# A change to a kernel

A Trainium2 kernel in Tile for eight cores. Each change is traced through the code before it is run; then its result is given, and at the end why.

## The inputs

From the reference program:

~~~python
D_MODEL = 1024
BATCH = 1
SEQ = 512
DEPTH = 1
NSA_HEADS = 8
NSA_KV_HEADS = 2
NSA_GROUP = NSA_HEADS // NSA_KV_HEADS
NSA_HEAD_DIM = 128
CMP_BLOCK = 32
CMP_STRIDE = 16
CMP_HIDDEN = 256
SEL_BLOCK = 64
SEL_TOPK = 16
WINDOW = 512
NSA_Q_BLOCK = 64
MLA_HEADS = 8
MLA_Q_RANK = 384
MLA_KV_RANK = 256
MLA_NOPE_DIM = 128
MLA_ROPE_DIM = 64
MLA_QK_DIM = MLA_NOPE_DIM + MLA_ROPE_DIM
MLA_V_DIM = 128
MLA_Q_BLOCK = 128
D_FF = 2816
CONV_WIDTH = 3
ROPE_THETA = 10000.0
NORM_EPS = 1e-6
NEG_INF = -1e30
SEL_FORCE = 1e9
W_NSA_Q = NSA_HEADS * NSA_HEAD_DIM
W_NSA_KV = NSA_KV_HEADS * NSA_HEAD_DIM
IN_SPLITS = (W_NSA_Q,
             W_NSA_KV, W_NSA_KV,
             W_NSA_KV, W_NSA_KV,
             W_NSA_KV, W_NSA_KV,
             3 * NSA_HEADS,
             MLA_Q_RANK, MLA_KV_RANK,
             MLA_ROPE_DIM,
             2 * D_MODEL)
IN_WIDTH = sum(IN_SPLITS)
IN_OFFSETS = tuple(int(v) for v in np.cumsum(IN_SPLITS)[:-1])
~~~

The reference program's inputs, by name, type and shape, before any split over the cores:

~~~text
x: bfloat16 [1, 512, 1024]
c: bfloat16 [1, 1024]
w_ada: bfloat16 [1, 1024, 6144]
b_ada: bfloat16 [1, 6144]
attn_norm: bfloat16 [1, 1024]
ffn_norm: bfloat16 [1, 1024]
w_in: bfloat16 [1, 1024, 5336]
nsa_q_norm: bfloat16 [1, 128]
nsa_kc_norm: bfloat16 [1, 128]
nsa_ks_norm: bfloat16 [1, 128]
nsa_kw_norm: bfloat16 [1, 128]
cmp_k_pe: bfloat16 [1, 32, 128]
cmp_k_w1: bfloat16 [1, 4096, 256]
cmp_k_w2: bfloat16 [1, 256, 128]
cmp_v_pe: bfloat16 [1, 32, 128]
cmp_v_w1: bfloat16 [1, 4096, 256]
cmp_v_w2: bfloat16 [1, 256, 128]
mla_cq_norm: bfloat16 [1, 384]
mla_ckv_norm: bfloat16 [1, 256]
w_uq: bfloat16 [1, 384, 1536]
w_ukv: bfloat16 [1, 256, 2048]
mla_q_norm: bfloat16 [1, 192]
mla_k_norm: bfloat16 [1, 192]
w_o: bfloat16 [1, 1024, 1024]
w_up: bfloat16 [1, 1024, 5632]
w_conv: bfloat16 [1, 3, 5632]
b_conv: bfloat16 [1, 5632]
w_down: bfloat16 [1, 2816, 1024]
~~~

## The kernel

This version passes the check below. Parts that the changes do not touch are left out, as marked.

~~~python
import numpy as np
import ml_dtypes
from concourse import bass, mybir
from concourse.kernels.custom_comms.mesh import tile_mesh_einops_device
BF = mybir.dt.bfloat16
F32 = mybir.dt.float32
HF = mybir.dt.float16
A = mybir.AluOpType
AF = mybir.ActivationFunctionType
AX = mybir.AxisListType
G = [list(range(8))]
EPS = 1e-6
NEG = -1e30
ds = bass.ds
def input_shard_spec():
    r = ("core_a", "core_b", "hbm")
    return {
        "c": (None, r),
        "w_ada": (None, r, None),
        "cmp_k_w1": (None, r, None),
        "cmp_v_w1": (None, r, None),
        "cmp_k_pe": (None, r, None),
        "cmp_v_pe": (None, r, None),
    }
def _consts():
# ... lines 26 to 42 left out
    for r in range(8):
        m = 1.0 if r < 4 else 0.0
        cc[r] = np.array([m, 1.0 - m, 1.0 / 384 if r < 4 else 1.0 / 256, -m], np.float32)
    ms = np.zeros((8, 2, 128), np.float16)
    for r in range(8):
        ms[r, 0 if r < 4 else 1] = 1.0
    return cb, ch, cs, cc, ms
def kernel(tc, ins, outs):
    nc = tc.nc
    V, S, P, T, Y = nc.vector, nc.scalar, nc.gpsimd, nc.tensor, nc.sync
# ... lines 53 to 63 left out
    def gather(dst, src, pat, stream=None):
        tile_mesh_einops_device(tc, dst, src, repeat=pat, replica_groups=G, stream=stream)
    def exchange(dst, src, pat, stream=None):
        tile_mesh_einops_device(tc, dst, src, rearrange=pat, replica_groups=G, stream=stream)
    with tc.sbuf_pool(name="sb", bufs=1) as sb, tc.sbuf_pool(name="wk", bufs=4) as wk, \
            tc.psum_pool(name="ps", bufs=2) as ps:
        def st(shape, dt, name, tag=None):
            return sb.tile(shape, dt, name=name, tag=tag or name)
        def wf(shape, dt=F32):
            return wk.tile(shape, dt, name="wf", tag="wf", bufs=2)
        def wb(shape, dt=HF):
            return wk.tile(shape, dt, name="wb", tag="wb", bufs=12)
        def tiny(n):
            return wk.tile([128, n], F32, name="tiny", tag="tiny", bufs=12)
        def sc4():
            return ps.tile([128, 512], F32, name="sc4", tag="sc4", bufs=4)
        def pt(shape, dt=HF):
            return ps.tile(shape, dt, name="pt", tag="pt")
        def po():
            return ps.tile([128, 512], F32, name="po", tag="po")
# ... lines 84 to 95 left out
        VT = st([77, 128], BF, "VT")
# ... lines 97 to 104 left out
        def load_gain(nm):
            n = ins[nm].shape[1]
            Y.dma_start(out=gr[:, goff[nm]:goff[nm] + n], in_=ins[nm][0:1, :])
# ... lines 108 to 138 left out
        def load_mid():
            V.tensor_copy(w1[0:1, 0, 0, 0:1], kvs[0:1, 0, 0, 0, 0:1])
            for kd, nm in enumerate(("cmp_k_w1", "cmp_v_w1")):
                Y.dma_start(out=w1[:, kd], in_=ins[nm][0].rearrange("(l p) n -> p l n", p=128))
            Y.dma_start(out=wukv[:], in_=ins["w_ukv"][0].rearrange("(a p) n -> p a n", p=128)[:, :, ds(pid * 256, 256)])
            Y.dma_start(out=wuq[:], in_=ins["w_uq"][0].rearrange("(a p) n -> p a n", p=128)[:, :, ds(pid * 192, 192)])
# ... lines 145 to 158 left out
        def load_late():
            for h in range(8):
                Y.dma_start(out=wadB[:, 512 * h:512 * h + 512], in_=ins["w_ada"][0][:, 2048 + 512 * h:2560 + 512 * h])
# ... lines 162 to 178 left out
        def filler(n, gate, w=512):
            fp = po()
            for _ in range(n):
                T.matmul(fp[:, 0:w], lhsT=gate, rhs=dum[:, 0:w], start=True, stop=True)
        def rsqrt(dst, ss, inv, n=1):
            V.tensor_scalar(dst, ss, inv, EPS, op0=A.mult, op1=A.add)
            P.tensor_tensor(dst, dst, nhalf[0:dst.shape[0], 0:n], op=A.pow)
        E = mybir.EngineType
        manual = tc.manual_schedule(engines={E.PE, E.DVE, E.Activation, E.SP})
        manual.__enter__()
        sc_t = st([128, 1], F32, "sc_t")
        S.activation(sc_t[:], cT[:], AF.Tanh, scale=0.5)
# ... lines 191 to 194 left out
        def mod_cols(wada, n, dst):
            mp = po()
            for i in range(n):
                T.matmul(mp[:, i:i + 1], lhsT=wada[:, i * 128:(i + 1) * 128], rhs=sc[:], start=True, stop=True)
            V.tensor_copy(dst, mp[:, 0:n])
# ... lines 200 to 212 left out
        for hf in range(2):
# ... lines 214 to 216 left out
            if hf == 0:
                V.tensor_copy(xT[:, 0:4, :], xt_ps[:])
            else:
                S.copy(xT[:, 4:8, :], xt_ps[:])
        xsrc = st([128, 4, 128], HF, "xsrc")
# ... lines 222 to 245 left out
        def rope64(out, x, cos, sin):
            n = x.shape[1]
            r1 = wb([128, n, 2, 64])
            r2 = wb([128, n, 2, 64])
            xm = x.rearrange("p n h d -> p (n h) d")
            V.tensor_tensor(r1[:].rearrange("p n h d -> p (n h) d"), xm, cos, op=A.mult)
            V.tensor_tensor(r2[:].rearrange("p n h d -> p (n h) d"), xm, sin, op=A.mult)
            V.tensor_tensor(out[:, :, 0, :], r1[:, :, 0, :], r2[:, :, 1, :], op=A.subtract)
            V.tensor_tensor(out[:, :, 1, :], r1[:, :, 1, :], r2[:, :, 0, :], op=A.add)
        def h4(t_):
            return t_.rearrange("p n (h d) -> p n h d", h=2)
# ... lines 257 to 268 left out
        GS = st([128, 128], HF, "GS")
# ... lines 270 to 304 left out
        def hmod(k):
            src = hTa[:, 4 * (k // 4):4 * (k // 4) + 4, k % 4, :]
            if k not in (2, 4, 6):
                V.tensor_scalar(hM[:, k], src, Aa[:, k:k + 1], Ba[:, k:k + 1], op0=A.mult, op1=A.add)
            else:
                S.activation(hM[:, k], src, AF.Identity, scale=Aa[:, k:k + 1], bias=Ba[:, k:k + 1])
        lss = st([128, 2], F32, "lss")
# ... lines 312 to 324 left out
        def q_mm(tp):
            qa = sc4()
            for u in range(2):
                for i, k in enumerate(korder):
                    T.matmul(qa[:, 131 * u:131 * u + 131], lhsT=hM[:, k, 2 * tp + u, :], rhs=wq[:, k, 0:131], start=(i == 0), stop=(i == 7))
            qpss[tp] = qa
        def bg_mm(tp):
            bg_ps = sc4()
            for u in range(2):
                for k in range(8):
                    T.matmul(bg_ps[:, 256 * u:256 * u + 256], lhsT=hM[:, k, 2 * tp + u, :], rhs=wqb[:, k, :], start=(k == 0), stop=(k == 7))
            S.activation(th[:, 2 * tp:2 * tp + 2, :], bg_ps[:].rearrange("p (a b) -> p a b", a=2), AF.Tanh, scale=0.5)
# ... lines 337 to 361 left out
        def q_tr(tp, qb):
            ts = slice(2 * tp, 2 * tp + 2)
            qt_ps = pt([128, 2, 128])
            for u in range(2):
                T.transpose(qt_ps[:, u, :], qb[:, u, :], identh)
            V.tensor_copy(qT[:, ts, :], qt_ps[:])
# ... lines 368 to 402 left out
        GK = st([128, 128], HF, "GK")
# ... lines 404 to 422 left out
        def u_scores(t, b):
            Sp = sc4()
            n = 128 * t
            if b < 2:
                ops = [(qT[:, t, :], kvR[:, 4 * b:4 * b + 4, 0, :])]
            else:
                ops = [(mN[:, 0, t, :], mN[:, 1]), (mR[:, 0, t, :], mR[:, 1])]
            last = len(ops) - 1
            if t > 0:
                for i, (l_, r_) in enumerate(ops):
                    T.matmul(Sp[:, 0:n], lhsT=l_, rhs=r_[:, 0:t, :], start=(i == 0), stop=(i == last))
            T.matmul(Sp[:, n:n + 128], lhsT=ident, rhs=mneg, start=True, stop=False)
            for i, (l_, r_) in enumerate(ops):
                T.matmul(Sp[:, n:n + 128], lhsT=l_, rhs=r_[:, t, :], start=False, stop=(i == last))
            state[t, b] = Sp
        def u_exp(t, b):
            n = 128 * (t + 1)
            Sp = state[t, b]
            V.tensor_reduce(nmx[:, t, b:b + 1], Sp[:, 0:n], axis=AX.X, op=A.max, negate=True)
            Pb = wk.tile([128, 512], HF, name="Pb", tag="Pb", bufs=4)
            S.activation(Pb[:, 0:n], Sp[:, 0:n], AF.Exp, scale=1.0, bias=nmx[:, t, b:b + 1],
                         accum_out=sums[:, t, b:b + 1])
            state[t, b] = Pb
        def u_scale(t, b):
            n = 128 * (t + 1)
            Pb = state[t, b]
            mul = tg3[:, t, 1 + b:2 + b] if b < 2 else 2.0
            V.reciprocal(sums[:, t, b:b + 1], sums[:, t, b:b + 1])
            V.tensor_scalar(Pb[:, 0:n], Pb[:, 0:n], sums[:, t, b:b + 1], mul, op0=A.mult, op1=A.mult)
        def u_tr(t, b):
            Pb = state[t, b]
            tp = pt([128, 4, 128])
            for i in range(t + 1):
                T.transpose(tp[:, i, :], Pb[:, i * 128:(i + 1) * 128], identh)
            PT = st([128, t + 1, 128], HF, "PT%d%d" % (t, b))
            if b == 1:
                S.copy(PT[:], tp[:, 0:t + 1, :])
            else:
                V.tensor_copy(PT[:], tp[:, 0:t + 1, :])
            state[t, b] = PT
        osrc = st([128, 2, 4, 2, 128], HF, "osrc")
        nosync = mybir.DependencyInfo(mybir.DependencyClass.NoSync, mybir.DependencyReason.DATA)
        def u_pv(t):
            O = po()
            for b in range(2):
                for i in range(t + 1):
                    T.matmul(O[:, 0:128], lhsT=state[t, b][:, i, :], rhs=kvR[:, 4 * b + i, 1, :], start=(b == 0 and i == 0), stop=False)
            last = T.matmul(O[:, 0:128], lhsT=PcT[:, t, :], rhs=vcc[:], start=False, stop=True)
            for i in range(t + 1):
                m_ = T.matmul(O[:, 128:256], lhsT=state[t, 2][:, i, :], rhs=mV[:, i, :], start=(i == 0), stop=(i == t))
                if i == 0:
                    tc.add_manual_dep(m_.ins, last.ins.name, nosync, reason="one open group per bank")
            ab = wb([128, 256])
            V.scalar_tensor_tensor(ab[:], th[:, t, :], 1.0, O[:, 0:256], op0=A.add, op1=A.mult)
            state[t, 3] = ab
        def u_out(t):
            ab = state[t, 3]
            ot = po()
            T.matmul(ot[:, 0:128], lhsT=ab[:, 0:128], rhs=identh, start=True, stop=False)
            T.matmul(ot[:, 0:128], lhsT=ab[:, 128:256], rhs=identh, start=False, stop=True)
            S.activation(osrc[:, t // 2, :, t % 2, :], ot[:, 0:128].unsqueeze(1).to_broadcast([128, 4, 128]), AF.Copy, scale=0.25)
# ... lines 484 to 504 left out
        def m_sq(tp):
            ts = slice(2 * tp, 2 * tp + 2)
            mq_, mk_, mvp = mst[tp]
            for i, src in ((1, mk_), (0, mq_)):
                for u in range(2):
                    S.activation(junk[:, 0:192], src[:, u, :], AF.Square, accum_out=mss[:, 2 * tp + u, i:i + 1])
            V.tensor_scalar(mss[:, ts, 1], mss[:, ts, 1], 1.0 / 192, EPS, op0=A.mult, op1=A.add)
            V.tensor_scalar(mss[:, ts, 0], mss[:, ts, 0], 192.0 * EPS, None, op0=A.add)
            m2 = mss[:, ts, :].rearrange("p a b -> p (a b)")
            P.tensor_tensor(m2, m2, nhalf[:, 0:4], op=A.pow)
            S.copy(mV[:, ts, :], mvp[:, 0:256].rearrange("p (a b) -> p a b", a=2))
        def m_ev(tp):
            ts = slice(2 * tp, 2 * tp + 2)
            mq_, mk_, mvp = mst[tp]
            mb = wk.tile([128, 2, 384], HF, name="mb", tag="mb", bufs=2)
            mx = wb([128, 2, 2, 64])
            for u in range(2):
                t = 2 * tp + u
                V.scalar_tensor_tensor(mx[:, u, 1, :], mk_[:, u, 128:192], mss[:, t, 1:2], gb[:, 576:640], op0=A.mult, op1=A.mult)
                V.scalar_tensor_tensor(mx[:, u, 0, :], mq_[:, u, 128:192], mss[:, t, 0:1], gb[:, 384:448], op0=A.mult, op1=A.mult)
            r1 = wb([128, 2, 4, 32])
            r2 = wb([128, 2, 4, 32])
            cos = cs[:, ts, 128:160].unsqueeze(2).to_broadcast([128, 2, 4, 32])
            sin = cs[:, ts, 160:192].unsqueeze(2).to_broadcast([128, 2, 4, 32])
            xm = mx[:].rearrange("p u i (h d) -> p u (i h) d", h=2)
            V.tensor_tensor(r1[:], xm, cos, op=A.mult)
            V.tensor_tensor(r2[:], xm, sin, op=A.mult)
            r1v = r1[:].rearrange("p u (i h) d -> p u i h d", h=2)
            r2v = r2[:].rearrange("p u (i h) d -> p u i h d", h=2)
            ov = mb[:, :, 256:384].rearrange("p u (i h d) -> p u i h d", i=2, h=2)
            V.tensor_tensor(ov[:, :, :, 0, :], r1v[:, :, :, 0, :], r2v[:, :, :, 1, :], op=A.subtract)
            V.tensor_tensor(ov[:, :, :, 1, :], r1v[:, :, :, 1, :], r2v[:, :, :, 0, :], op=A.add)
            for u in range(2):
                t = 2 * tp + u
                V.scalar_tensor_tensor(mb[:, u, 128:256], mk_[:, u, 0:128], mss[:, t, 1:2], GK[:], op0=A.mult, op1=A.mult)
            V.tensor_tensor(mb[:, :, 0:128], mq_[:, :, 0:128], mss[:, ts, 0:1].to_broadcast([128, 2, 128]), op=A.mult)
            mst[tp] = mb
        def m_tr(tp):
            ts = slice(2 * tp, 2 * tp + 2)
            mb = mst[tp]
            mt = pt([128, 2, 4, 128])
            for u in range(2):
                T.transpose(mt[:, u, 0, :], mb[:, u, 0:128], identh)
                T.transpose(mt[:, u, 1, :], mb[:, u, 128:256], identh)
                T.transpose(mt[0:64, u, 2, :], mb[:, u, 256:320], identh)
                T.transpose(mt[0:64, u, 3, :], mb[:, u, 320:384], identh)
            (V.tensor_copy if tp == 0 else S.copy)(mN[:, :, ts, :].rearrange("p a b c -> p b a c"), mt[:, :, 0:2, :])
            (V.tensor_copy if tp == 0 else S.copy)(mR[:, :, ts, :].rearrange("p a b c -> p b a c"), mt[0:64, :, 2:4, :])
        hid = st([128, 4, 31], HF, "hid")
        kcs = st([31, 1], F32, "kcs")
# ... lines 555 to 565 left out
            zpe = st([128, 4], F32, "zpe")
            V.tensor_copy(zpe[:], zp[:, 124:128])
            z = st([128, 4, 31], F32, "z")
            V.tensor_tensor(z[:], zp[:, 0:124].rearrange("p (a b) -> p a b", a=4), zpe[:].unsqueeze(2).to_broadcast([128, 4, 31]), op=A.add)
            zt = st([128, 4, 31], F32, "zt")
            S.activation(zt[:], z[:], AF.Tanh, scale=0.5)
            cst["z"] = (z, zt)
        def c_2():
            z, zt = cst["z"]
            V.tensor_scalar(zt[:], zt[:], 0.5, 0.5, op0=A.mult, op1=A.add)
            V.tensor_tensor(hid[:], zt[:], z[:], op=A.mult)
            kc_ps = po()
            for kd in range(2):
                for hf in range(2):
                    T.matmul(kc_ps[0:31, kd * 128:(kd + 1) * 128], lhsT=hid[:, kd * 2 + hf, :], rhs=w2[:, kd, hf, :],
                             start=(hf == 0), stop=(hf == 1))
            S.activation(junk[0:31, 0:128], kc_ps[0:31, 0:128], AF.Square, accum_out=kcs[:])
            S.copy(vcc[:], kc_ps[0:31, 128:256])
            cst["kc"] = kc_ps
        def c_3():
            kc_ps = cst["kc"]
            rsqrt(kcs[:], kcs[:], 1.0 / 128)
            kcb = st([31, 128], HF, "kcb")
            V.scalar_tensor_tensor(kcb[:], kc_ps[0:31, 0:128], kcs[:], gb[0:31, 128:256], op0=A.mult, op1=A.mult)
            cst["kcb"] = kcb
        def c_4():
            kct_ps = pt([128, 31])
            T.transpose(kct_ps[:, 0:31], cst["kcb"][:], identh[0:31, 0:31])
            V.tensor_copy(kcT[:], kct_ps[:, 0:31])
        Pc = st([128, 4, 31], HF, "Pc")
        cnm = st([128, 4], F32, "cnm")
        def c_5a(h):
            Sc = po()
            for t in (2 * h, 2 * h + 1):
                T.matmul(Sc[:, t * 31:(t + 1) * 31], lhsT=ident, rhs=cmask[:, t * 31:(t + 1) * 31], start=True, stop=False)
                T.matmul(Sc[:, t * 31:(t + 1) * 31], lhsT=qT[:, t, :], rhs=kcT[:], start=False, stop=True)
            cst["sc", h] = Sc
        def c_5b(h):
            Sc = cst["sc", h]
            ts = slice(2 * h, 2 * h + 2)
            V.tensor_reduce(cnm[:, ts], Sc[:, 62 * h:62 * h + 62].rearrange("p (t n) -> p t n", t=2), axis=AX.X, op=A.max, negate=True)
            V.tensor_scalar(cnm[:, ts], cnm[:, ts], 1e29, None, op0=A.min)
            for t in (2 * h, 2 * h + 1):
                S.activation(Pc[:, t, :], Sc[:, t * 31:(t + 1) * 31], AF.Exp, scale=1.0, bias=cnm[:, t:t + 1],
                             accum_out=sums[:, t, 3:4])
        cfc = st([128, 4], F32, "cfc")
        def c_6a(h):
            ts = slice(2 * h, 2 * h + 2)
            V.tensor_scalar(cfc[:, ts], sums[:, ts, 3], 1e-30, None, op0=A.max)
            V.reciprocal(cfc[:, ts], cfc[:, ts])
            V.tensor_tensor(cfc[:, ts], tg3[:, ts, 0], cfc[:, ts], op=A.mult)
            V.tensor_tensor(Pc[:, ts], Pc[:, ts], cfc[:, ts].unsqueeze(2).to_broadcast([128, 2, 31]), op=A.mult)
        def c_6b(h):
            ts = slice(2 * h, 2 * h + 2)
            pct = pt([128, 2, 128])
            for t in range(2):
                T.transpose(pct[0:31, t, :], Pc[:, 2 * h + t, :], identh)
            V.tensor_copy(PcT[:, ts], pct[0:31])
        mpart2 = st([128, 32], F32, "mpart2")
        mall2 = st([128, 8, 32], F32, "mall2")
        def mod2_a():
            mod_cols(wadB, 32, mpart2[:])
            gather(mall2[:], mpart2[:], "R p f -> S p R f", stream="mod")
        wo = st([128, 8, 256], BF, "wo")
        Afo = st([128, 2], F32, "Afo")
        gaA = st([128, 2], F32, "gaA")
        Bfh = st([128, 8], HF, "Bfh")
        gAF = st([128, 512], F32, "gAF")
        dg = st([128, 4, 128], HF, "dg", "xn")
        AxT = st([128, 2, 2, 128], F32, "AxT")
        def mod2_b():
            msum2 = st([128, 32], F32, "msum2")
            V.tensor_reduce(msum2[:], mall2[:].rearrange("p r c -> p c r"), axis=AX.X, op=A.add)
            V.tensor_tensor(msum2[:], msum2[:], vc[:, 16:48], op=A.add)
            Af = st([128, 8], F32, "Af")
            V.scalar_tensor_tensor(Af[:], msum2[:, 16:24], 1.0, vc[:, 56:64], op0=A.add, op1=A.mult)
            V.tensor_copy(Afo[:], Af[:, ds(q4 * 2, 2)])
            V.tensor_copy(Bfh[:], msum2[:, 8:16])
            gc = st([128, 2, 2], F32, "gc")
            V.tensor_copy(gc[:, 0, :], msum2[:, ds(q4 * 2, 2)])
            V.tensor_copy(gc[:, 1, :], msum2[:, ds(q4 * 2 + 24, 2)])
            V.tensor_tensor(gaA[:], gc[:, 0, :], Afo[:], op=A.mult)
            for i in range(4):
                S.activation(dg[:, i, :], identh, AF.Copy, scale=gc[:, i // 2, i % 2:i % 2 + 1])
        def mod2_c():
            gp = po()
            T.matmul(gp[:], lhsT=ones[:], rhs=dg[:], start=True, stop=True)
            S.copy(gAF[:], gp[:])
        def mod2_d():
            xqt = pt([128, 2, 2, 128], BF)
            for h in range(2):
                for f in range(2):
                    T.transpose(xqt[:, h, f, :], xq[:, h, 128 * f:128 * f + 128], ident)
            for f in range(2):
                S.activation(AxT[:, :, f, :], xqt[:, :, f, :], AF.Copy, scale=Afo[:, f:f + 1])
        WT = st([128, 3, 8], F32, "WT")
        WTh = st([128, 3, 4], F32, "WTh")
        WS = st([128, 3, 2], F32, "WS")
        D = st([128, 3, 2, 3, 128], HF, "D")
        yb = st([128, 3, 2, 514], HF, "yb")
        def conv_w():
            cw = pt([128, 3, 8], BF)
            for a in range(3):
                n = 128 if a < 2 else 96
                T.transpose(cw[0:n, a, 0:8], W4[:, a * 128:a * 128 + n], ident[0:8, 0:8])
            for n, sl in ((128, slice(0, 2)), (96, slice(2, 3))):
                V.tensor_copy(WT[0:n, sl, :], cw[0:n, sl, :])
                V.tensor_scalar(WTh[0:n, sl, 0:3], WT[0:n, sl, 0:3], 0.5, None, op0=A.mult)
                V.tensor_reduce(WS[0:n, sl, :], WT[0:n, sl, 0:6].rearrange("p a (v t) -> p a v t", v=2), axis=AX.X, op=A.add)
        def conv_d(a):
            n = 128 if a < 2 else 96
            for vg in range(2):
                for tp in range(3):
                    if (vg * 3 + tp) % 3 == 2:
                        P.tensor_scalar(D[0:n, a, vg, tp, 0:n], identh[0:n, 0:n], WT[0:n, a, vg * 3 + tp:vg * 3 + tp + 1], None,
                                        op0=A.mult)
                    else:
                        S.activation(D[0:n, a, vg, tp, 0:n], identh[0:n, 0:n], AF.Copy, scale=WT[0:n, a, vg * 3 + tp:vg * 3 + tp + 1])
        wup = st([128, 8, 2, 352], BF, "wup", "W12")
        wd = [st([128, 4, 3, 256], BF, "wd%d" % h, tg_) for h, tg_ in enumerate(("L6", "La6"))]
        def load_wo():
            V.tensor_copy(wo[0:1, 0, 0:1], latA[0:1, 0, 0, 0:1])
            wov = ins["w_o"][0].rearrange("(k p) n -> p k n", p=128)
            for h in range(2):
                Y.dma_start(out=wo[:, 4 * h:4 * h + 4], in_=wov[:, 4 * h:4 * h + 4, ds(q4 * 256, 256)])
        def load_ffn():
            V.tensor_copy(wup[0:1, 0, 0, 0:1], zA[0:1, 0, 0:1])
            wupv = ins["w_up"][0].rearrange("(k p) n -> p k n", p=128)
            for h in range(4):
                ks = slice(2 * h, 2 * h + 2)
                Y.dma_start(out=wup[:, ks, 0], in_=wupv[:, ks, ds(pid * 352, 352)])
                Y.dma_start(out=wup[:, ks, 1], in_=wupv[:, ks, ds(pid * 352 + 2816, 352)])
            wdv = ins["w_down"][0].rearrange("(r f) n -> f r n", r=8)
            for h, w_ in enumerate(wd):
                P.memset(w_[96:128, :, 2, :], 0.0)
                for a in range(3):
                    n = 128 if a < 2 else 96
                    Y.dma_start(out=w_[0:n, :, a, :], in_=wdv[128 * a:128 * a + n, 4 * h:4 * h + 4, ds(q4 * 256, 256)])
        bp = st([128, 3, 2], F32, "bp")
        cbias = st([128, 3, 2], F32, "cbias")
        cbh = st([128, 3, 2], F32, "cbh")
        def bprime():
            bp_ps = po()
            for a in range(3):
                n = 128 if a < 2 else 96
                for vg in range(2):
                    c0 = 2 * a + vg
                    for k in range(8):
                        T.matmul(bp_ps[0:n, c0:c0 + 1], lhsT=wup[:, k, vg, a * 128:a * 128 + n], rhs=Bfh[:, k:k + 1],
                                 start=(k == 0), stop=(k == 7))
            bpf = bp_ps[:, 0:6].rearrange("p (a v) -> p a v", a=3)
            for n, asl in ((128, slice(0, 2)), (96, slice(2, 3))):
                V.tensor_copy(bp[0:n, asl], bpf[0:n, asl])
                V.tensor_scalar(yb[0:n, asl, :, 0:2], bp[0:n, asl].unsqueeze(3).to_broadcast([n, asl.stop - asl.start, 2, 2]),
                                -1.0, None, op0=A.mult)
                V.tensor_tensor(cbias[0:n, asl], bp[0:n, asl], WS[0:n, asl], op=A.mult)
                V.tensor_tensor(cbias[0:n, asl], cbias[0:n, asl], WT[0:n, asl, 6:8], op=A.add)
                V.tensor_scalar(cbh[0:n, asl], cbias[0:n, asl], 0.5, None, op0=A.mult)
        manual.__exit__(None, None, None)
        manual = tc.manual_schedule(engines={E.SP})
        manual.__enter__()
        x1h = st([128, 2, 256], F32, "x1h")
        R = st([128, 512], F32, "R")
        h2a, acts, x1m = {}, {}, {}
        def o_ex(h):
            oA = st([128, 8, 128], HF, "oA%d" % h)
            exchange(oA[:], osrc[:, h].rearrange("p q b f -> p (q b) f"), "R p S f -> S p R f", stream="o%d" % h)
            x1m[h] = oA
        def x1_fa(h):
            oA = x1m[h]
            xp = po()
            for f in range(2):
                for k in range(8):
                    T.matmul(xp[:, 128 * f:128 * f + 128], lhsT=wo[:, k, 128 * f:128 * f + 128], rhs=oA[:, k, :],
                             start=(k == 0), stop=(k == 7))
            x1m[h, 0] = xp
        def x1_fb(h):
            xp = x1m[h, 0]
            h2s = st([128, 2, 128], BF, "h2s%d" % h)
            for f in range(2):
                V.scalar_tensor_tensor(h2s[:, f, :], xp[:, 128 * f:128 * f + 128], gaA[:, f:f + 1], AxT[:, h, f, :],
                                       op0=A.mult, op1=A.add)
            h2 = st([128, 8, 2, 128], BF, "h2a%d" % h, "A8" if h == 0 else "H8")
            gather(h2[:], h2s[:], "R p k t -> S p R k t", stream="x%d" % h)
            h2a[h] = h2
        def x1_ta(h):
            oA = x1m[h]
            x1p = po()
            for k in range(8):
                T.matmul(x1p[:, 0:256], lhsT=oA[:, k, :], rhs=wo[:, k, :], start=(k == 0), stop=(k == 7))
            x1m[h, 1] = x1p
        def x1_tb(h):
            x1p = x1m[h, 1]
            V.tensor_tensor(x1h[:, h, :], x1p[:, 0:256], gAF[:, 0:256], op=A.mult)
            V.tensor_tensor(x1h[:, h, :], x1h[:, h, :], xq[:, h, :], op=A.add)
            s1 = st([128, 1], F32, "s1%d" % h)
            S.activation(junk[:, 0:256], x1h[:, h, :], AF.Square, accum_out=s1[:])
            s1a = st([128, 8], F32, "s1a%d" % h)
            gather(s1a[:], s1[:], "R p o -> S p (R o)", stream="s%d" % h)
            x1m[h] = s1a
        def x1_r(h):
            s1a = x1m[h]
            rs = st([128, 2], F32, "rs%d" % h)
            V.tensor_reduce(rs[:], s1a[:].rearrange("p (q b) -> p b q", b=2), axis=AX.X, op=A.add)
            rsqrt(rs[:], rs[:], 1.0 / 1024, 2)
            rd = st([128, 2, 128], HF, "rd%d" % h)
            for t in range(2):
                V.tensor_scalar(rd[:, t, :], identh, rs[:, t:t + 1], None, op0=A.mult)
            r_ps = po()
            T.matmul(r_ps[:, 0:256], lhsT=ones[:], rhs=rd[:].rearrange("p a b -> p (a b)"), start=True, stop=True)
            S.copy(R[:, 256 * h:256 * h + 256], r_ps[:, 0:256])
        def up(h, a):
            n = 128 if a < 2 else 96
            yp = sc4()
            for vg in range(2):
                for k in range(8):
                    T.matmul(yp[0:n, 256 * vg:256 * vg + 256], lhsT=wup[:, k, vg, a * 128:a * 128 + n],
                             rhs=h2a[h][:, 2 * (k // 2):2 * (k // 2) + 2, k % 2, :], start=(k == 0), stop=(k == 7))
            V.tensor_tensor(yb[0:n, a, :, 2 + 256 * h:258 + 256 * h], yp[0:n, :].rearrange("p (v t) -> p v t", v=2),
                            R[0:n, 256 * h:256 * h + 256].unsqueeze(1).to_broadcast([n, 2, 256]), op=A.mult)
        asrcs = {}
        for h in range(2):
            for a in range(3):
                asrcs[h, a] = st([128, 4, 2, 128], BF, "asrc%d%d" % (h, a))
            P.memset(asrcs[h, 2][96:128], 0.0)
        def conv(h, a):
            n = 128 if a < 2 else 96
            cv = po()
            for vg in (1, 0):
                for tp in range(3):
                    T.matmul(cv[0:n, 256 * vg:256 * vg + 256], lhsT=D[0:n, a, vg, tp, 0:n],
                             rhs=yb[0:n, a, vg, 256 * h + tp:256 * h + tp + 256], start=(tp == 0), stop=(tp == 2))
            uv, ug = cv[0:n, 0:256], cv[0:n, 256:512]
            tg = wb([128, 256], BF)
            S.activation(tg[0:n, :], ug, AF.Tanh, scale=0.5, bias=cbh[0:n, a, 1:2])
            vh = wb([128, 256], BF)
            S.activation(vh[0:n, :], uv, AF.Identity, scale=0.5, bias=cbh[0:n, a, 0:1])
            gv = wb([128, 256], BF)
            V.scalar_tensor_tensor(gv[0:n, :], ug, cbias[0:n, a, 1:2], vh[0:n, :], op0=A.add, op1=A.mult)
            asrc = asrcs[h, a]
            V.scalar_tensor_tensor(asrc[0:n, 0].rearrange("p b t -> p (b t)"), tg[0:n, :], 1.0, gv[0:n, :], op0=A.add, op1=A.mult)
            V.tensor_copy(asrc[0:n, 1], asrc[0:n, 0])
            V.tensor_copy(asrc[0:n, 2:4], asrc[0:n, 0:2])
            act = st([128, 8, 128], BF, "act%d%d" % (h, a))
            exchange(act[:], asrc[:].rearrange("p q b t -> p (q b) t"), "R p S f -> S p R f", stream="a%d%d" % (h, a))
            acts[h, a] = act
        ov = outs[0][0].rearrange("(h b p) (q c) -> h b p q c", h=2, b=2, q=4)
        y2 = {}
        def down(h, a):
            if a == 0:
                y2[h] = sc4()
            for r in range(8):
                T.matmul(y2[h][:, 0:256], lhsT=acts[h, a][:, r, :], rhs=wd[r // 4][:, r % 4, a, :],
                         start=(r == 0 and a == 0), stop=(r == 7 and a == 2))
        def fin(h):
            yg = wf([128, 256])
            V.tensor_tensor(yg[:], y2[h][:, 0:256], gAF[:, 256:512], op=A.mult)
            x2 = st([128, 256], BF, "x2%d" % h)
            V.tensor_tensor(x2[:], yg[:], x1h[:, h, :], op=A.add)
            fn = st([128, 8, 256], BF, "fin%d" % h, "z4" if h == 0 else "Q6")
            gather(fn[:], x2[:], "R p f -> S p R f", stream="f%d" % h)
            fv = fn[:].rearrange("p (q b) c -> p b q c", b=2)
            Y.dma_start(out=ov[h, 0], in_=fv[:, 0])
            S.dma_start(out=ov[h, 1], in_=fv[:, 1])
        compress1()
        load_mid2()
        load_late()
        u_scores(1, 0)
        u_scores(1, 1)
        u_exp(1, 0)
        u_exp(1, 1)
        u_scores(0, 0)
        u_scores(0, 1)
        u_exp(0, 0)
        u_exp(0, 1)
        m_mm(0)
        m_sq(0)
        c_1()
        u_scale(1, 0)
        u_scale(1, 1)
        u_tr(1, 0)
        u_tr(1, 1)
        c_2()
        m_ev(0)
        c_3()
        qb1 = q_ev(1)
        bg_mm(0)
        bg_mm(1)
        m_tr(0)
        u_scale(0, 0)
        u_scale(0, 1)
        q_tr(1, qb1)
        u_tr(0, 0)
        u_tr(0, 1)
        c_4()
        u_scores(1, 2)
        u_scores(0, 2)
        c_5a(0)
        c_5b(0)
        conv_w()
        load_wo()
        load_ffn()
        manual.__exit__(None, None, None)
        manual = tc.manual_schedule(engines={E.SP, E.DVE, E.PE})
        manual.__enter__()
        u_exp(1, 2)
        u_exp(0, 2)
        mod2_a()
        m_mm(1)
        u_scale(1, 2)
        u_scale(0, 2)
        u_tr(1, 2)
        u_tr(0, 2)
        c_6a(0)
        c_6b(0)
        m_sq(1)
        u_pv(1)
        u_pv(0)
        u_scores(3, 0)
        u_out(1)
        u_out(0)
        o_ex(0)
        mod2_b()
        u_scores(3, 1)
        m_ev(1)
        mod2_d()
        m_tr(1)
        u_exp(3, 0)
        u_exp(3, 1)
        conv_d(0)
        c_5a(1)
        u_scores(2, 0)
        u_exp(2, 0)
        u_scale(3, 0)
        x1_fa(0)
        c_5b(1)
        u_scores(2, 1)
        u_tr(3, 0)
        x1_fb(0)
        u_exp(2, 1)
        u_scale(3, 1)
        u_scores(3, 2)
        u_tr(3, 1)
        c_6a(1)
        u_exp(3, 2)
        conv_d(1)
        u_scale(2, 0)
        u_scores(2, 2)
        c_6b(1)
        u_tr(2, 0)
        u_exp(2, 2)
        u_scale(2, 1)
        u_tr(2, 1)
        mod2_c()
        x1_ta(0)
        u_scale(3, 2)
        u_tr(3, 2)
        x1_tb(0)
        u_scale(2, 2)
        u_tr(2, 2)
        u_pv(3)
        u_pv(2)
        u_out(3)
        u_out(2)
        o_ex(1)
        x1_r(0)
        manual.__exit__(None, None, None)
        manual = tc.manual_schedule(engines={E.SP})
        manual.__enter__()
        conv_d(2)
        bprime()
        up(0, 0)
        up(0, 1)
        x1_fa(1)
        x1_fb(1)
        x1_ta(1)
        x1_tb(1)
        conv(0, 0)
        up(0, 2)
        conv(0, 1)
        x1_r(1)
        conv(0, 2)
        up(1, 0)
        up(1, 1)
        conv(1, 0)
        down(0, 0)
        up(1, 2)
        conv(1, 1)
        down(0, 1)
        conv(1, 2)
        down(0, 2)
        fin(0)
        for a in range(3):
            down(1, a)
        fin(1)
        manual.__exit__(None, None, None)
~~~

## The check

Each version is built for the chip and then run in the instruction-level simulator with its race detector on. The run must end, and the outputs must be finite and agree with the reference within bounds. A version can fail by a data race, a semaphore race, a deadlock, NaN or inf, wrong values, a read of memory that it has not written, or a refusal by the build. The simulator fills memory that was never written with NaN and refuses most reads of bytes that still belong to an earlier tile. Tile gives a tile its slot at its first write; tiles of one tag take their slots in the order in which the code first writes them, while other ready work may be reordered; a deadlock over slots is found when the kernel is built. The race detector takes semaphore waits and drains, with what follows from them, as order. Queue order serves between TensorE's matmuls and transposes, except in the row-tile case below; on another engine it does not order a compute instruction's write after an earlier compute instruction's read, whatever the distance. It also counts as data races, when nothing orders them, two engines on one PSUM bank and 32-partition quadrant, reads included; two matmuls from different row tiles of one tiling mode into one bank and quadrant; and two Pool instructions in which different Q7 cores both read or both write the same 16 partitions, the cores being counted from each operand's start partition. A wait on an engine's compute instruction covers its earlier compute instructions. Most reads of SBUF or PSUM bytes last written under another tensor's name are refused, padding included.

## Change 1, to the kernel above

~~~diff
--- before.py
+++ after.py
@@ -763,7 +763,7 @@
             s1a = st([128, 8], F32, "s1a%d" % h)
             gather(s1a[:], s1[:], "R p o -> S p (R o)", stream="s%d" % h)
             x1m[h] = s1a
-        def x1_r(h):
+        def x1_ra(h):
             s1a = x1m[h]
             rs = st([128, 2], F32, "rs%d" % h)
             V.tensor_reduce(rs[:], s1a[:].rearrange("p (q b) -> p b q", b=2), axis=AX.X, op=A.add)
@@ -771,6 +771,9 @@
             rd = st([128, 2, 128], HF, "rd%d" % h)
             for t in range(2):
                 V.tensor_scalar(rd[:, t, :], identh, rs[:, t:t + 1], None, op0=A.mult)
+            x1m[h, 2] = rd
+        def x1_rb(h):
+            rd = x1m[h, 2]
             r_ps = po()
             T.matmul(r_ps[:, 0:256], lhsT=ones[:], rhs=rd[:].rearrange("p a b -> p (a b)"), start=True, stop=True)
             S.copy(R[:, 256 * h:256 * h + 256], r_ps[:, 0:256])
@@ -781,6 +784,10 @@
                 for k in range(8):
                     T.matmul(yp[0:n, 256 * vg:256 * vg + 256], lhsT=wup[:, k, vg, a * 128:a * 128 + n],
                              rhs=h2a[h][:, 2 * (k // 2):2 * (k // 2) + 2, k % 2, :], start=(k == 0), stop=(k == 7))
+            x1m[h, a, 4] = yp
+        def up_ev(h, a):
+            n = 128 if a < 2 else 96
+            yp = x1m[h, a, 4]
             V.tensor_tensor(yb[0:n, a, :, 2 + 256 * h:258 + 256 * h], yp[0:n, :].rearrange("p (v t) -> p v t", v=2),
                             R[0:n, 256 * h:256 * h + 256].unsqueeze(1).to_broadcast([n, 2, 256]), op=A.mult)
         asrcs = {}
@@ -788,7 +795,7 @@
             for a in range(3):
                 asrcs[h, a] = st([128, 4, 2, 128], BF, "asrc%d%d" % (h, a))
             P.memset(asrcs[h, 2][96:128], 0.0)
-        def conv(h, a):
+        def conv_a(h, a):
             n = 128 if a < 2 else 96
             cv = po()
             for vg in (1, 0):
@@ -800,6 +807,10 @@
             S.activation(tg[0:n, :], ug, AF.Tanh, scale=0.5, bias=cbh[0:n, a, 1:2])
             vh = wb([128, 256], BF)
             S.activation(vh[0:n, :], uv, AF.Identity, scale=0.5, bias=cbh[0:n, a, 0:1])
+            x1m[h, a, 3] = (ug, tg, vh)
+        def conv_b(h, a):
+            n = 128 if a < 2 else 96
+            ug, tg, vh = x1m[h, a, 3]
             gv = wb([128, 256], BF)
             V.scalar_tensor_tensor(gv[0:n, :], ug, cbias[0:n, a, 1:2], vh[0:n, :], op0=A.add, op1=A.mult)
             asrc = asrcs[h, a]
@@ -889,6 +900,7 @@
         u_scores(3, 1)
         m_ev(1)
         mod2_d()
+        mod2_c()
         m_tr(1)
         u_exp(3, 0)
         u_exp(3, 1)
@@ -898,11 +910,13 @@
         u_exp(2, 0)
         u_scale(3, 0)
         x1_fa(0)
+        x1_fb(0)
         c_5b(1)
         u_scores(2, 1)
         u_tr(3, 0)
-        x1_fb(0)
+        x1_ta(0)
         u_exp(2, 1)
+        x1_tb(0)
         u_scale(3, 1)
         u_scores(3, 2)
         u_tr(3, 1)
@@ -916,44 +930,52 @@
         u_exp(2, 2)
         u_scale(2, 1)
         u_tr(2, 1)
-        mod2_c()
-        x1_ta(0)
+        conv_d(2)
+        bprime()
         u_scale(3, 2)
         u_tr(3, 2)
-        x1_tb(0)
+        x1_ra(0)
         u_scale(2, 2)
         u_tr(2, 2)
         u_pv(3)
         u_pv(2)
         u_out(3)
         u_out(2)
+        x1_rb(0)
         o_ex(1)
-        x1_r(0)
-        manual.__exit__(None, None, None)
-        manual = tc.manual_schedule(engines={E.SP})
-        manual.__enter__()
-        conv_d(2)
-        bprime()
         up(0, 0)
+        up_ev(0, 0)
         up(0, 1)
+        up_ev(0, 1)
         x1_fa(1)
+        x1_ta(1)
         x1_fb(1)
-        x1_ta(1)
+        conv_a(0, 0)
         x1_tb(1)
-        conv(0, 0)
         up(0, 2)
-        conv(0, 1)
-        x1_r(1)
-        conv(0, 2)
+        up_ev(0, 2)
+        conv_b(0, 0)
+        conv_a(0, 1)
+        conv_a(0, 2)
+        conv_b(0, 1)
+        x1_ra(1)
         up(1, 0)
+        conv_b(0, 2)
+        x1_rb(1)
+        up_ev(1, 0)
         up(1, 1)
-        conv(1, 0)
+        up_ev(1, 1)
+        conv_a(1, 0)
         down(0, 0)
         up(1, 2)
-        conv(1, 1)
+        up_ev(1, 2)
+        conv_b(1, 0)
+        conv_a(1, 1)
         down(0, 1)
-        conv(1, 2)
+        conv_a(1, 2)
+        conv_b(1, 1)
         down(0, 2)
+        conv_b(1, 2)
         fin(0)
         for a in range(3):
             down(1, a)
~~~

### Trace

1. The diff, hunk by hunk.
   - `x1_r` becomes `x1_ra` (rs, rd, stored at `x1m[h, 2]`) and `x1_rb` (po tile `r_ps`, S copy into R).
   - `up` keeps its matmuls into an sc4 tile stored at `x1m[h, a, 4]`; `up_ev` does the V write into `yb`.
   - `conv` becomes `conv_a` (po tile `cv`, S writes `tg` and `vh`, stored at `x1m[h, a, 3]`) and `conv_b` (V writes `gv` and asrc, then exchange).
   - `mod2_c` (po, gAF) moves up to follow `mod2_d`.
   - `x1_fb(0)` moves before `c_5b(1)`; `x1_ta(0)` and `x1_tb(0)` move up to surround `u_exp(2, 1)`.
   - `conv_d(2)` and `bprime` move before `u_scale(3, 2)`. The exit and re-entry to `{E.SP}` go away, so the tail runs with SP, DVE and PE in written order; its calls are reordered.

2. Do the dictionary keys collide or get replaced too early? Integer keys `x1m[h]` hold oA from `o_ex`, then s1a from `x1_tb`. For h = 0 the order is `o_ex(0)`, `x1_fa(0)`, `x1_fb(0)`, `x1_ta(0)`, `x1_tb(0)`, `x1_ra(0)`; both oA readers precede the overwrite. For h = 1 it is `x1_fa(1)`, `x1_ta(1)`, `x1_fb(1)`, `x1_tb(1)`, `x1_ra(1)`, the same. Pairs `(h,0)`, `(h,1)`, `(h,2)` hold xp, x1p, rd. Triples end in 3 or 4 and never equal a pair. `conv_b` gets `ug`, an access pattern on the same cv tile, with the same n recomputed.

3. Is every moved read after its writer?
   - `x1_tb(0)` reads `gAF[:, 0:256]`; `S.copy(gAF[:], gp[:])` is in `mod2_c`, now earlier. `mod2_c` reads `dg`, written by S in `mod2_b`, and `ones`, a constant whose writer is left out and whose reader `mod2_c` still follows the early setup.
   - `x1_fb(0)` reads gaA (`mod2_b`) and AxT (`mod2_d`), both earlier.
   - `bprime` reads Bfh (`mod2_b`), wup (`load_ffn`, in the previous block), and WS and WT (`conv_w`, likewise).
   - `up(0, 0)` reads h2a[0], gathered in `x1_fb(0)`. `up_ev(0, 0)` reads R[0:256], copied in `x1_rb(0)` before it.
   - `up_ev(1, 0)` follows `x1_rb(1)`, which writes R[256:512]; `up(1, 0)` stands earlier but touches no R.

4. Does the convolution read unwritten yb? `conv_a(0, 0)` reads columns tp..tp+255, so 0 to 257. Columns 0:2 come from `bprime`, 2:258 from `up_ev(0, 0)`. `conv_a(0, 2)`, with n = 96, follows `up_ev(0, 2)`. The last, `conv_a(1, 2)`, reads 256 to 513: 256:258 from `up_ev(0, 2)` and 258:514 from `up_ev(1, 2)`, both before it. D[.., 2, ..] is filled by `conv_d(2)`, before `conv_a(0, 2)`. cbh and cbias come from `bprime`. Every read has its bytes.

5. Can the two po slots deadlock now that PE and DVE are in fixed order? Each first write needs at most one other po tile still waiting for a later-written reader.
   - After `u_out(0)`, `gp` is read at once by S. Then `Sc` (`c_5a(1)`) and `xp` (`x1_fa(0)`) fill both slots. `x1_fb(0)` frees xp; `c_5b(1)` frees Sc, by its V reduce and two S exps. Only then comes `x1_ta(0)`, whose x1p is freed by `x1_tb(0)`.
   - `bp_ps` is read within `bprime`. `u_pv(3)`, `u_pv(2)`, `u_out(3)`, `u_out(2)` and `x1_rb(0)` each drain their own tile.
   - Middle: `xp1` and `x1p1` fill both. `x1_fb(1)` frees one, then `conv_a(0, 0)` takes it. `x1_tb(1)` and `conv_b(0, 0)` free both before `conv_a(0, 1)` and `conv_a(0, 2)` refill them.
   - `conv_b(0, 1)` frees one before r_ps of `x1_rb(1)`; `conv_b(0, 2)` has freed the other and the S copy frees r_ps, before `conv_a(1, 0)`.
   - Last: `conv_b(1, 0)` precedes `conv_a(1, 1)`; `conv_a(1, 2)` then takes the second slot with only cv(1,1) live; `conv_b(1, 1)` and `conv_b(1, 2)` drain. No point has three live.

6. Do sc4, pt and wb hold up? In the tail, up tiles for (0,0), (0,1), (0,2) are read at once. At `up(1, 0)` one is live until `up_ev(1, 0)`; after `down(0, 0)` y2[0] is held to `fin(0)`, with one up tile beside it. That is two of four. The Sp tiles of the attention part are all read by `u_exp(2, 2)` before `up(0, 0)`. The moves change no pt user; `mt`, `xqt` and each `tp` are evacuated in their own function. For wb, at `conv_a(0, 2)` the live tiles are tg and vh of two calls, four, and gv makes five of twelve. In the split functions creation order equals first-write order, since each tile is written immediately after its call.

7. Could an in-order DVE wait on something behind it? `x1_ra(0)` waits for s1a: gather of s1, from an S square of x1h[:, 0], written by V in `x1_tb(0)`, earlier. Its `rsqrt` goes V, then Pool pow, then V; Pool's input is already behind it. DVE then continues to `u_scale(2, 2)`. PE at `bprime` waits for wup DMAs, gated by `V.tensor_copy(wup[0:1, 0, 0, 0:1], zA[0:1, 0, 0:1])` in the previous block and by the former W12 tile, whose users are partly left out but were all written before `load_ffn`. SP stays in written order, so the wup transfers come ahead of the later traffic. Each wait therefore points to an instruction written earlier.

8. Do tiles sharing a tag with h2a suffer? `h2a0` takes tag A8 on `x1_fb(0)`, which moved only past `c_5b(1)`, `u_scores(2, 1)` and `u_tr(3, 0)`. Those read Sc, cnm, mN/mR/qT/kvR and Pb, none of which is a tile in A8 as printed. `h2a1` (H8) now follows `x1_ta(1)`, which reads oA1 and wo. The late fn tags are unchanged.

9. Are PSUM groups and banks safe? Within a yp bank the vg = 0 group ends before the vg = 1 `start=True`; the Trainium skill's PSUM page says that flag clears bits, not data, so the finished half survives. The same holds for cv, with groups in order (1, 0), and for xp. Each bank's readers, ACT for tg/vh and DVE for gv, are on one tile, so Tile orders them; splitting the function does not move gv onto another tile. `ug` is held across `conv_a(0, 2)`, which writes a different bank.

10. Pool work: `conv_d(2)` issues tensor_scalar on D[0:96] from partition 0 and the pow works in place from partition 0, so the core-to-partition mapping is the same. The 96:128 memsets of asrc were not moved. Collectives change order identically on all eight cores, each one after `mod2_a` with its own stream name.

11. Weighing: no operand changed shape, dtype or engine and no tile was added. The riskiest item is the po ring under fixed PE/DVE order, where `conv_a(0, 1)` and `conv_a(0, 2)` both run ahead; the line `conv_b(0, 0)` before them, together with `x1_tb(1)`, closes it. c_1, m_mm and q_ev are partly unseen, but nothing in the diff rests on them. The forecast is that the version passes.

Verdict before the run: it passes the check (chance of passing: 90 in 100).

### Result

The version passed the check.

## Why change 1 passed

A near version read memory that it had not written, or went out of bounds:

~~~text
concourse.bass_interp.WorkerFailure: Worker process crashed during simulation: 1 (exit code 1), 3 (exit code 1), 6 (exit code 1)
Worker 1 raised RuntimeError: Attempt to read data for sbuf tensor R_526 (id: 122) accessed memory that's uninitialized
(The other workers' errors are in this exception's `raised`, and on stderr.)
~~~

From that version to this one:

~~~diff
--- before.py
+++ after.py
@@ -785,4 +785,8 @@
                     T.matmul(yp[0:n, 256 * vg:256 * vg + 256], lhsT=wup[:, k, vg, a * 128:a * 128 + n],
                              rhs=h2a[h][:, 2 * (k // 2):2 * (k // 2) + 2, k % 2, :], start=(k == 0), stop=(k == 7))
+            x1m[h, a, 4] = yp
+        def up_ev(h, a):
+            n = 128 if a < 2 else 96
+            yp = x1m[h, a, 4]
             V.tensor_tensor(yb[0:n, a, :, 2 + 256 * h:258 + 256 * h], yp[0:n, :].rearrange("p (v t) -> p v t", v=2),
                             R[0:n, 256 * h:256 * h + 256].unsqueeze(1).to_broadcast([n, 2, 256]), op=A.mult)
@@ -941,5 +945,7 @@
         o_ex(1)
         up(0, 0)
+        up_ev(0, 0)
         up(0, 1)
+        up_ev(0, 1)
         x1_fa(1)
         x1_ta(1)
@@ -948,4 +954,5 @@
         x1_tb(1)
         up(0, 2)
+        up_ev(0, 2)
         conv_b(0, 0)
         conv_a(0, 1)
@@ -956,8 +963,11 @@
         conv_b(0, 2)
         x1_rb(1)
+        up_ev(1, 0)
         up(1, 1)
+        up_ev(1, 1)
         conv_a(1, 0)
         down(0, 0)
         up(1, 2)
+        up_ev(1, 2)
         conv_b(1, 0)
         conv_a(1, 1)
~~~

The weak spot is `R[:, 256:512]`, filled only by `S.copy(R[:, 256 * h:256 * h + 256], r_ps[:, 0:256])` in `x1_rb(1)`. The new order writes `up(1, 0)` before `x1_rb(1)`, so the eight-step matmuls run early. This is safe because `up` now ends at `x1m[h, a, 4] = yp`, and the only reader of R, the `V.tensor_tensor` in `up_ev`, is called as `up_ev(1, 0)` after `x1_rb(1)`. Tile then sees the write before the read and makes VectorE wait for ScalarE.

The near version kept that `V.tensor_tensor` inside `up`, with `up(1, 0)` still ahead of `x1_rb(1)`. In written order the read of R came before any write of its second half, so there was no producer to wait for. Its message, "sbuf tensor R_526 ... accessed memory that's uninitialized", fits that; the message names no instruction, but that `V.tensor_tensor` is the only reader of R, and `up(1, 0)` is the only call of it written before its half is filled. The first half was never at risk: `x1_rb(0)` precedes `up(0, 0)`.

The deciding rule is how Tile records accesses: a dependency follows written order, so a reader written first waits for nothing. In the original kernel `x1_r(1)` stood before `up(1, 0)`.

On a chip. No chip run of this version is shown, and a pass in the simulator leaves that open.

The trace in hindsight. Step 3 decided it: "`up_ev(1, 0)` follows `x1_rb(1)`, which writes R[256:512]". Step 11 instead ranked the po ring as riskiest; step 5's count of at most two live tiles holds.

Step 8 is false in "mN/mR": `c_5b(1)`, `u_scores(2, 1)` and `u_tr(3, 0)` read neither, since b = 1 takes the `b < 2` branch with qT and kvR. Step 10 is false in "Collectives change order": after mod and o0 the written order is x0, s0, o1, x1, s1, a00, a01, a02, a10, a11, a12, f0, f1 before and after. Step 11 is inexact in "partly unseen": `m_mm` and `q_ev` are left out whole, and only `c_1` is printed in part.

Steps 7 and 8 lean on left-out lines for the earlier users of W12, A8 and H8; the pass settles those doubts for the simulator.

To carry over. When matmuls are hoisted above the step that fills a buffer their evacuation multiplies by, check that the evacuating read was split off and is still written after that fill.
